# A change to a kernel

A Trainium2 kernel in Tile for eight cores. Each change is traced through the code before it is run; then its result is given, and at the end why.

## The inputs

From the reference program:

~~~python
D_MODEL = 2048
BATCH = 1
SEQ = 512
DEPTH = 1
BRANCH_W = D_MODEL // 2
HEAD_DIM = 128
N_HEADS_A = BRANCH_W // HEAD_DIM
DH_A = HEAD_DIM // 2
DV_A = HEAD_DIM
N_HEADS_B = BRANCH_W // HEAD_DIM
N_KV_B = N_HEADS_B // 4
GROUP_B = N_HEADS_B // N_KV_B
DH_B = HEAD_DIM
ROPE_THETA = 10000.0
GRID_W = 64
Q_BLOCK = 128
EPS = 1e-6
COL_SIZES = (
    N_HEADS_A * 2 * DH_A,
    N_HEADS_A * 2 * DH_A,
    N_HEADS_A * DV_A,
    BRANCH_W,
    N_HEADS_B * DH_B,
    N_KV_B * DH_B,
    N_KV_B * DH_B,
    BRANCH_W,
    D_MODEL,
    D_MODEL,
)
COL_TOTAL = int(sum(COL_SIZES))
SPLIT_POINTS = tuple(int(c) for c in np.cumsum(COL_SIZES)[:-1])
kernel_name = "hybrid_gated_diffattn_axialgqa_block"
_drawn_inputs = setup_float32
def setup_float32(seed: int = 0) -> dict:
    key = jax.random.key(0)
    ks = jax.random.split(key, 16)
    f32 = jnp.float32
    x = jax.random.normal(ks[0], (BATCH, SEQ, D_MODEL), f32)
    norm_g = 1.0 + 0.01 * jax.random.normal(ks[1], (DEPTH, D_MODEL), f32)
    w_in = jax.random.normal(ks[2], (DEPTH, D_MODEL, COL_TOTAL), f32) * D_MODEL ** -0.5
    lambda_q1 = 0.1 * jax.random.normal(ks[3], (DEPTH, DH_A), f32)
    lambda_k1 = 0.1 * jax.random.normal(ks[4], (DEPTH, DH_A), f32)
    lambda_q2 = 0.1 * jax.random.normal(ks[5], (DEPTH, DH_A), f32)
    lambda_k2 = 0.1 * jax.random.normal(ks[6], (DEPTH, DH_A), f32)
    subln_g = 1.0 + 0.01 * jax.random.normal(ks[7], (DEPTH, DV_A), f32)
    q_norm_g = 1.0 + 0.01 * jax.random.normal(ks[8], (DEPTH, DH_B), f32)
    k_norm_g = 1.0 + 0.01 * jax.random.normal(ks[9], (DEPTH, DH_B), f32)
    w_out_a = jax.random.normal(ks[10], (DEPTH, BRANCH_W, D_MODEL), f32) * BRANCH_W ** -0.5
    w_out_b = jax.random.normal(ks[11], (DEPTH, BRANCH_W, D_MODEL), f32) * BRANCH_W ** -0.5
    w_o = jax.random.normal(ks[12], (DEPTH, D_MODEL, D_MODEL), f32) * D_MODEL ** -0.5
    final_g = 1.0 + 0.01 * jax.random.normal(ks[13], (D_MODEL,), f32)
    return {"x": x, "norm_g": norm_g, "w_in": w_in,
            "lambda_q1": lambda_q1, "lambda_k1": lambda_k1,
            "lambda_q2": lambda_q2, "lambda_k2": lambda_k2,
            "subln_g": subln_g, "q_norm_g": q_norm_g, "k_norm_g": k_norm_g,
            "w_out_a": w_out_a, "w_out_b": w_out_b, "w_o": w_o, "final_g": final_g}
def setup_float32(seed=0):
    import zlib
    import numpy as np
    out = dict(_drawn_inputs(seed))
    spreads = {}
    factors = {'norm_g': 8.0,
     'lambda_q1': 8.0,
     'lambda_k1': 5.961,
     'lambda_q2': 8.0,
     'lambda_k2': 2.728,
     'subln_g': 8.0,
     'q_norm_g': 8.0,
     'k_norm_g': 8.0,
     'final_g': 5.551}
    for name, (base, spread) in spreads.items():
        noise = np.random.default_rng([zlib.crc32(name.encode()), seed]).standard_normal(out[name].shape)
        drawn = base * np.exp(spread * noise) if base else spread * noise
        out[name] = __import__('jax').numpy.asarray(drawn.astype(out[name].dtype))
    for name, factor in factors.items():
        out[name] = (out[name] * factor).astype(out[name].dtype)
    return out
def setup_inputs():
    return {k: jnp.asarray(v).astype(jnp.bfloat16) for k, v in setup_float32(0).items()}
~~~

## The kernel

This version passes the check below.

~~~python
import numpy as np
from concourse import mybir
import concourse.bass as bass
from concourse.libnrt import (
    PhysicalAddress,
    get_dma_mask_from_physical,
    logical_to_physical_core_id,
)
from concourse.masks import make_identity
BF = mybir.dt.bfloat16
F16 = mybir.dt.float16
F32 = mybir.dt.float32
I32 = mybir.dt.int32
AF = mybir.ActivationFunctionType
OP = mybir.AluOpType
AX = mybir.AxisListType
EPS = 1e-6
GROUPS = [list(range(8))]
def input_shard_spec():
    return {}
def _tables():
    inv = 1.0 / (10000.0 ** (np.arange(0, 64, 2, dtype=np.float32) / np.float32(64)))
    s = np.arange(512, dtype=np.float32)
    angs = [s[:, None] * inv, np.floor(s / 64)[:, None] * inv, (s % 64)[:, None] * inv]
    cos = np.concatenate([np.concatenate([np.cos(a), np.cos(a)], 1) for a in angs], 1)
    sin = np.concatenate([np.concatenate([-np.sin(a), np.sin(a)], 1) for a in angs], 1)
    both = np.stack([cos, sin], 1).reshape(4, 128, 2, 192).transpose(1, 2, 0, 3)
    return np.ascontiguousarray(both.reshape(128, 2 * 4 * 192)).astype(np.float16)
def _kv_tables():
    full = _tables().reshape(128, 2, 4, 192)
    out = np.zeros((8, 128, 514), np.float16)
    for r in range(8):
        if r < 4:
            half = full[:, :, :, 64 + 64 * (r % 2):128 + 64 * (r % 2)]
            out[r, :, 512] = 1
        else:
            half = np.zeros((128, 2, 4, 64), np.float16)
            half[:, 0] = 1
            out[r, :, 513] = 1
        out[r, :, :512] = half.reshape(128, 512)
    return out
def kernel(tc, ins, outs):
    nc = tc.nc
    x, w = ins["x"], ins["w_in"]
    tab = nc.inline_tensor(_tables(), name="ropetab")
    kvtab = nc.inline_tensor(_kv_tables(), name="kvtab")
    out = outs[0]
    pid_sp = nc.sync.partition_id()
    o128 = nc.sync.snap(pid_sp * 128)
    o64 = nc.sync.snap(pid_sp * 64)
    o256 = nc.sync.snap(pid_sp * 256)
    ohalf = nc.sync.snap((pid_sp % 2) * 64)
    g2p = nc.gpsimd.snap((nc.gpsimd.partition_id() // 4) * 2)
    with (
        tc.sbuf_pool(name="sb", bufs=1) as sb,
        tc.psum_pool(name="ps", bufs=1) as ps,
        tc.manual_schedule(
            engines={
                mybir.EngineType.PE, mybir.EngineType.DVE, mybir.EngineType.Activation,
                mybir.EngineType.Pool,
            }
        ),
    ):
        def t(shape, dt, name, bufs=None, tag=None):
            kw = {}
            if bufs:
                kw = dict(bufs=bufs, tag=tag or name)
            return sb.tile(shape, dt, name=name, **kw)
        def acc(name, tag="f"):
            return ps.tile([128, 512], F32, name=name, tag=tag, bufs=2)
        def po(name, shape=(128, 512)):
            return ps.tile(list(shape), F32, name=name, tag="o", bufs=2)
        turn = [0]
        def bank(name, n=None):
            turn[0] = turn[0] + 1 if n is None else n
            return ps.tile([128, 512], F32, name=name, tag=("tp", "kv")[turn[0] % 2], bufs=1)
        def rsqrt_steps(dst, src, n, scale, tagp, eps=None):
            v = t([128, n], F32, tagp + "_v")
            h = t([128, n], F32, tagp + "_h")
            y = t([128, n], F32, tagp + "_y")
            q = t([128, n], F32, tagp + "_q")
            if eps is None:
                nc.vector.tensor_scalar(v[:], src, scale, EPS, op0=OP.mult, op1=OP.add)
            else:
                nc.vector.scalar_tensor_tensor(v[:], src, scale, eps, op0=OP.mult, op1=OP.add)
            yield
            nc.vector.tensor_scalar(
                y[:].bitcast(I32), v[:].bitcast(I32), 1, None, op0=OP.logical_shift_right
            )
            nc.vector.tensor_scalar(h[:], v[:], -0.5, None, op0=OP.mult)
            yield
            nc.vector.tensor_scalar(
                y[:].bitcast(I32), y[:].bitcast(I32), -1.0, float(0x5F3759DF),
                op0=OP.mult, op1=OP.add,
            )
            for it in range(2):
                yield
                nc.vector.tensor_tensor(q[:], y[:], y[:], op=OP.mult)
                yield
                nc.vector.tensor_tensor(q[:], q[:], h[:], op=OP.mult)
                yield
                nc.vector.scalar_tensor_tensor(
                    dst if it == 1 else y[:], q[:], 1.5, y[:], op0=OP.add, op1=OP.mult
                )
        def rsqrt(*args):
            for _ in rsqrt_steps(*args):
                pass
        xt = t([128, 4, 2048], BF, "xt", bufs=1, tag="xm")
        gn16 = t([16, 128], BF, "gn16")
        w1 = t([128, 16, 4, 128], BF, "w1", bufs=1, tag="w1")
        wkv = t([128, 16, 64], BF, "wkv")
        wz = t([128, 16, 2, 128], BF, "wz", bufs=1, tag="wz")
        wg = t([128, 16, 2, 256], BF, "wg", bufs=1, tag="wg")
        rt = t([128, 2, 4, 192], F16, "rt", bufs=1, tag="rt")
        lam4 = t([128, 4, 64], BF, "lam4")
        gq = t([128, 128], BF, "gq")
        gk = t([128, 64], BF, "gk")
        kt = t([128, 514], F16, "kt")
        gs = t([128, 128], BF, "gs")
        gf = t([128, 256], BF, "gf")
        xr = x[0].rearrange("(s p) d -> p s d", p=128)
        wr = w[0].rearrange("(k p) c -> p k c", p=128)
        def load_x(c):
            nc.sync.dma_start(
                out=xt[:, :, c * 256:(c + 1) * 256], in_=xr[:, :, c * 256:(c + 1) * 256]
            )
        def load_gate(j, base, kk, n):
            ks = slice(n * kk, n * kk + n)
            nc.sync.dma_start(out=wg[:, ks, j, :], in_=wr[:, ks, bass.ds(o256 + base, 256)])
        def load_w1(k, n):
            ks = slice(k, k + n)
            for j, base in enumerate((4096, 0, 1024, 2048)):
                nc.sync.dma_start(
                    out=w1[:, ks, j, :], in_=wr[:, ks, bass.ds(o128 + base, 128)]
                )
        load_x(0)
        nc.scalar.dma_start(out=gn16[:], in_=ins["norm_g"][0].rearrange("(k p) -> k p", p=128))
        load_x(1)
        for c in range(8):
            ks = slice(2 * c, 2 * c + 4)
            load_w1(2 * c, 2)
            if c % 2 == 0:
                load_gate(0, 6656, c // 2, 4)
                nc.sync.dma_start(out=wkv[:, ks, :], in_=wr[:, ks, bass.ds(o64 + 5120, 64)])
            if c < 6:
                load_x(c + 2)
            if c == 5:
                nc.sync.dma_start(out=kt[:], in_=kvtab[bass.ds(pid_sp, 1), :, :].rearrange("r p c -> (r p) c"))
                nc.sync.dma_start(
                    out=gk[:], in_=ins["k_norm_g"][0, bass.ds(ohalf, 64)].partition_broadcast(128)
                )
        def load_small():
            nc.scalar.dma_start(out=rt[:], in_=tab[:, :].rearrange("p (a s c) -> p a s c", a=2, s=4))
            for tl, n in ((gq, "q_norm_g"), (gs, "subln_g")):
                nc.scalar.dma_start(out=tl[:], in_=ins[n][0].partition_broadcast(128))
            for j, n in enumerate(("lambda_q1", "lambda_k1", "lambda_q2", "lambda_k2")):
                nc.scalar.dma_start(out=lam4[:, j, :], in_=ins[n][0].partition_broadcast(128))
        for kk in range(2):
            for j, base in enumerate((3072, 5632)):
                ks = slice(8 * kk, 8 * kk + 8)
                nc.sync.dma_start(
                    out=wz[:, ks, j, :], in_=wr[:, ks, bass.ds(o128 + base, 128)]
                )
        idb = t([128, 128], BF, "idb")
        idh = t([128, 128], F16, "idh")
        onesh = t([128, 128], F16, "onesh")
        epst = t([128, 1], F32, "epst")
        nc.vector.memset(epst[:], EPS)
        sqd = t([128, 1], F32, "sqd")
        nc.scalar.activation(sqd[:], epst[:], AF.Tanh)
        warm = t([128, 512], BF, "warm", bufs=1, tag="junk")
        nc.vector.memset(warm[:], 0.0)
        wp = bank("wp")
        for i in range(8):
            nc.tensor.matmul(wp[:], warm[:, 0:128], warm[:], start=True, stop=True)
        make_identity(nc, idb[:])
        fallt = t([128, 4, 8, 129], F32, "fallt")
        nc.gpsimd.memset(fallt[:], 0.0)
        nc.vector.tensor_copy(idh[:], idb[:])
        nc.vector.memset(onesh[:], 1.0)
        xpb = [
            b[:].bitcast(BF).rearrange("p (h s c) -> p h s c", h=2, s=4)[:, 0]
            for b in (bank("xpb0", 0), po("xpb1"), bank("xpb2", 1), acc("xpb3"))
        ]
        nc.tensor.transpose(xpb[1][:, 0, 0:16], gn16[:], idb[0:16, 0:16])
        gT = t([128, 16], F32, "gT")
        nc.vector.tensor_copy(gT[:], xpb[1][:, 0, 0:16])
        xT = t([128, 16, 512], F16, "xT")
        qkv = [acc(f"qkv{s}", "sf"[s % 2]) for s in range(4)]
        kvp = bank("kvp", 1)
        gpa = po("gpa")
        junk = t([128, 512], BF, "junk", bufs=1, tag="junk")
        ss = t([128, 4, 4], F32, "ss")
        def xpose(k):
            xp = xpb[k if k < 4 else k % 2]
            for s in range(4):
                nc.tensor.transpose(xp[:, s, :], xt[:, s, k * 128:(k + 1) * 128], idb[:])
            src = xp.rearrange("p a b -> p (a b)")
            if k < 4 and k % 2:
                nc.scalar.activation(xT[:, k, :], src, AF.Copy, scale=gT[:, k:k + 1])
            else:
                nc.vector.tensor_scalar(xT[:, k, :], src, gT[:, k:k + 1], None, op0=OP.mult)
        def squares(h):
            for s in range(4):
                nc.scalar.activation(
                    junk[:], xt[:, s, h * 512:(h + 1) * 512], AF.Square, accum_out=ss[:, s, h:h + 1]
                )
        def proj_gate(k):
            nc.tensor.matmul(
                gpa[:], wg[:, k, 0, 0:128], xT[:, k, :], start=(k == 0), stop=(k == 15)
            )
        def proj_kv(k, s):
            nc.tensor.matmul(
                kvp[:, s * 64:(s + 1) * 64], xT[:, k, s * 128:(s + 1) * 128], wkv[:, k, :],
                start=(k == 0 and s == 0), stop=(k == 15), skip_group_check=True,
            )
        def proj(k, s):
            nc.tensor.matmul(
                qkv[s][:], xT[:, k, s * 128:(s + 1) * 128], w1[:, k].rearrange("p a b -> p (a b)"),
                start=(k == 0), stop=(k == 15),
            )
        TAIL = 12
        for k in range(4):
            xpose(k)
        for h in range(4):
            squares(h)
            if h == 1:
                load_small()
        done = 4
        for k in range(TAIL):
            for s in range(4):
                proj(k, s)
                if s == 1 and k == 10:
                    xpose(done)
                    done += 1
            proj_gate(k)
            for s in range(4):
                proj_kv(k, s)
            if done < 16:
                xpose(done)
                done += 1
        assert done == 16
        sst = t([128, 4], F32, "sst")
        nc.vector.reduce_sum(sst[:], ss[:], axis=AX.X)
        rstd = t([128, 4], F32, "rstd")
        rsqrt(rstd[:], sst[:], 4, 1.0 / 2048, "rx")
        hrstd = t([128, 4], F32, "hrstd")
        dgr = t([128, 4, 128], F16, "dgr")
        nlam = t([128, 1], F32, "nlam")
        def rest_of_stats():
            nc.vector.tensor_scalar(hrstd[:], rstd[:], 0.5, None, op0=OP.mult)
            for s in range(4):
                nc.vector.tensor_scalar(dgr[:, s, :], idh[:], rstd[:, s:s + 1], None, op0=OP.mult)
            lprod = t([128, 2, 64], F32, "lprod")
            nc.vector.tensor_tensor(lprod[:], lam4[:, 0::2, :], lam4[:, 1::2, :], op=OP.mult)
            nc.vector.reduce_sum(lsum[:], lprod[:], axis=AX.X)
        lsum = t([128, 2], F32, "lsum")
        def lam():
            lexp = t([128, 2], F32, "lexp")
            nc.scalar.activation(lexp[:], lsum[:], AF.Exp)
            nc.vector.scalar_tensor_tensor(
                nlam[:], lexp[:, 1:2], -0.2, lexp[:, 0:1], op0=OP.add, op1=OP.subtract
            )
        tabf = t([128, 2, 4, 384], F16, "tabf")
        tabk = t([128, 2, 4, 64], F16, "tabk")
        def swapped(ap):
            return ap.rearrange("p (b h f) -> p b h f", h=2, f=32)[:, :, ::-1, :]
        def blocks(ap):
            return ap.rearrange("p (b h f) -> p b h f", h=2, f=32)
        gsw = t([128, 128], BF, "gsw")
        flags = t([128, 2], F32, "flags")
        ge = t([128, 64], F32, "ge")
        gesw = t([128, 64], F32, "gesw")
        nc.gpsimd.tensor_copy(flags[:], kt[:, 512:514])
        nc.gpsimd.tensor_scalar(
            ge[:], gk[:], flags[:, 0:1], flags[:, 1:2], op0=OP.mult, op1=OP.add
        )
        nc.gpsimd.tensor_copy(blocks(gesw[:]), swapped(ge[:]))
        for a, gg in ((0, ge), (1, gesw)):
            nc.gpsimd.tensor_tensor(
                tabk[:, a], kt[:, 256 * a:256 * a + 256].rearrange("p (s c) -> p s c", s=4),
                gg[:].unsqueeze(1).to_broadcast([128, 4, 64]), op=OP.mult,
            )
        nc.gpsimd.tensor_copy(blocks(gsw[:]), swapped(gq[:]))
        for a, gg in ((0, gq), (1, gsw)):
            nc.gpsimd.tensor_copy(
                tabf[:, a, :, 128:384].rearrange("p s (b c) -> p s b c", b=4),
                rt[:, a, :, 0:64].unsqueeze(2).to_broadcast([128, 4, 4, 64]),
            )
            nc.gpsimd.tensor_tensor(
                tabf[:, a, :, 0:128], rt[:, a, :, 64:192],
                gg[:].unsqueeze(1).to_broadcast([128, 4, 128]), op=OP.mult,
            )
        wts = t([128, 32, 256], BF, "wts", bufs=1, tag="w1")
        woa, wob, wo = wts[:, 0:8], wts[:, 8:16], wts[:, 16:32]
        def load_out(dst, n, k, m):
            nc.sync.dma_start(
                out=dst[:, k:k + m],
                in_=ins[n][0].rearrange("(k p) c -> p k c", p=128)[:, k:k + m, bass.ds(o256, 256)],
            )
        xres = t([128, 4, 256], BF, "xres")
        kvm = t([128, 256], F16, "kvm")
        kvx = t([128, 264], F16, "kvx")
        kvall = t([128, 8, 264], F16, "kvall")
        oallA = [t([128, 8, 256], BF, f"oallA{h}") for h in range(2)]
        oallB = [t([128, 8, 256], BF, f"oallB{h}") for h in range(2)]
        mallt = t([128, 4, 8, 256], BF, "mallt", bufs=1, tag="xm")
        def send(cc, j, dst, src, local=None):
            inc = cc.remote_dma_broadcast_einops(
                dst, src, remote_sem=cc.sems[j], repeat="R p f -> S p R f", local_sem=local
            )
            cc.wait_inc(cc.sems[j], inc, acquire=[dst])
        X = t([128, 4, 512], F16, "X")
        R = t([128, 4, 384], F16, "R")
        qTA = t([128, 512], F16, "qTA")
        kTA = t([128, 512], F16, "kTA")
        kqTB = t([128, 2, 512], F16, "kqTB")
        kTB, qTB = kqTB[:, 0], kqTB[:, 1]
        ssqk = t([128, 8], F32, "ssqk")
        ssp = t([128, 4], F32, "ssp")
        rqk = t([128, 8], F32, "rqk")
        scq = t([128, 4], F32, "scq")
        ZA = t([128, 4, 128], BF, "ZA")
        ZB = t([128, 4, 128], BF, "ZB")
        thg = t([128, 2, 2, 512], BF, "thg")
        rbc = t([128, 512], F16, "rbc")
        Rq = t([128, 4, 128], F16, "Rq")
        def rope(s):
            nc.scalar.activation(X[:, s, :], qkv[s][:], AF.Copy, scale=rstd[:, s:s + 1])
            t1 = t([128, 384], F16, "t1", bufs=2)
            t2 = t([128, 384], F16, "t2", bufs=2)
            nc.vector.tensor_tensor(t1[:], X[:, s, 0:384], tabf[:, 0, s, :], op=OP.mult)
            nc.vector.tensor_tensor(
                blocks(t2[:]), swapped(X[:, s, 0:384]), blocks(tabf[:, 1, s, :]), op=OP.mult
            )
            nc.vector.tensor_tensor(R[:, s, :], t1[:], t2[:], op=OP.add)
            jq = t([128, 128], F16, "jq", bufs=2)
            nc.scalar.activation(jq[:], X[:, s, 0:128], AF.Square, accum_out=ssqk[:, s:s + 1])
        def halves(b, dt=F16):
            return b[:].bitcast(dt).rearrange("p (h s c) -> p h s c", h=2, s=4)
        def rope_T(s):
            for j in range(2):
                nc.tensor.transpose(rT[j][:, s, :], R[:, s, (j + 1) * 128:(j + 2) * 128], idh[:])
        def flat(ap):
            return ap.rearrange("p a b -> p (a b)")
        later = []
        def z_post(s, zp):
            th_z = t([128, 256], F32, "th_z", bufs=2)
            zs = t([128, 256], F32, "zs", bufs=2)
            za = t([128, 128], F32, "za", bufs=2)
            def one():
                nc.scalar.activation(th_z[:], zp[:, 0:256], AF.Tanh, scale=hrstd[:, s:s + 1])
            def two():
                nc.vector.scalar_tensor_tensor(
                    zs[:], th_z[:], 1.0, zp[:, 0:256], op0=OP.add, op1=OP.mult
                )
                nc.gpsimd.tensor_scalar(ZB[:, s, :], zs[:, 128:256], hrstd[:, s:s + 1], None, op0=OP.mult)
                nc.gpsimd.tensor_scalar(za[:], zs[:, 0:128], hrstd[:, s:s + 1], 0.8, op0=OP.mult, op1=OP.mult)
                nc.gpsimd.tensor_tensor(ZA[:, s, :], za[:], gs[:], op=OP.mult)
            later.append([("A", one), ("D", two)])
        def gate_act(b, c, src):
            gt = t([128, 512], F32, "gt", bufs=2)
            def one():
                nc.vector.tensor_tensor(gt[:], src, rbc[:], op=OP.mult)
            def two():
                nc.scalar.activation(thg[:, b, c, :], gt[:], AF.Tanh, scale=0.5)
            later.append([("D", one), ("A", two)])
        def run_later(kinds="DADA"):
            for kind in kinds:
                for steps in list(later):
                    if steps[0][0] == kind:
                        steps.pop(0)[1]()
                        if not steps:
                            later.remove(steps)
        def filler():
            used = [0]
            def fill_bank(name):
                while len(later) > 2:
                    later[0].pop(0)[1]()
                    if not later[0]:
                        later.pop(0)
                used[0] += 1
                return bank(name, 1) if used[0] % 3 == 0 else acc(name)
            def z(s):
                zp = fill_bank(f"zp{s}")
                for k in range(16):
                    nc.tensor.matmul(
                        zp[:, 0:256], xT[:, k, s * 128:(s + 1) * 128],
                        wz[:, k].rearrange("p a b -> p (a b)"), start=(k == 0), stop=(k == 15),
                    )
                    if k == 15:
                        z_post(s, zp)
                    yield 1
            def gate(b, c):
                gp = fill_bank(f"gp{b}{c}")
                for k in range(16):
                    nc.tensor.matmul(
                        gp[:], wg[:, k, b, c * 128:(c + 1) * 128], xT[:, k, :],
                        start=(k == 0), stop=(k == 15),
                    )
                    if k == 15:
                        gate_act(b, c, gp[:])
                    yield 2
            yield from gate(0, 1)
            for s in range(4):
                yield from z(s)
            yield from gate(1, 0)
            yield from gate(1, 1)
        FA, FA2, FB, FB2 = (2, 3, 3, 3), (13, 13, 9, 4), (4, 6, 8, 8), (2, 3, 6)
        fillit = filler()
        filled = [0]
        def fill(n):
            while n > 0:
                step = next(fillit, None)
                if step is None:
                    return
                n -= step
                filled[0] += step
        denA = t([128, 4, 2], F32, "denA")
        denB = t([128, 4], F32, "denB")
        vB = t([128, 4, 128], F16, "vB")
        kn = t([128, 4, 128], F16, "kn")
        def a_score(q, h):
            sp = acc(f"sA{q}{h}", "s")
            nc.tensor.matmul(
                sp[:], qTA[64 * h:64 * h + 64, q * 128:(q + 1) * 128],
                kTA[64 * h:64 * h + 64, :], start=True, stop=True,
            )
            return sp
        def row_max(sp):
            nb = t([128, 1], F32, "nb", bufs=4)
            nc.vector.reduce_max(nb[:], sp[:], axis=AX.X, negate=True)
            return nb
        def expo(sp, nb, h, den):
            P = t([128, 512], BF, f"P{h}", bufs=2)
            nc.scalar.activation(P[:], sp[:], AF.Exp, bias=nb[:], accum_out=den)
            return P
        def combine(q, P1, P2):
            c = t([128, 1], F32, "cmb", bufs=2)
            Pc = t([128, 512], BF, "Pc", bufs=2)
            nc.vector.reciprocal(c[:], denA[:, q, 1:2])
            yield
            nc.vector.scalar_tensor_tensor(
                c[:], c[:], nlam[:], denA[:, q, 0:1], op0=OP.mult, op1=OP.mult
            )
            yield
            nc.vector.tensor_scalar(P2[:], P2[:], c[:], None, op0=OP.mult)
            nc.vector.tensor_tensor(Pc[:], P1[:], P2[:], op=OP.add)
            yield Pc
        def pv(o, q, PT, V):
            for kb in range(4):
                nc.tensor.matmul(
                    o[:, q * 128:(q + 1) * 128], PT[:, kb * 128:(kb + 1) * 128], V(kb),
                    start=(kb == 0), stop=(kb == 3),
                )
        def kv_own():
            nc.vector.tensor_tensor(
                kvm[:].rearrange("p (s c) -> p s c", s=4),
                kvp[:, 0:256].rearrange("p (s c) -> p s c", s=4),
                rstd[:].unsqueeze(2).to_broadcast([128, 4, 64]), op=OP.mult,
            )
            for s in range(4):
                jk = t([128, 64], F16, "jk", bufs=2)
                nc.scalar.activation(
                    jk[:], kvm[:, s * 64:(s + 1) * 64], AF.Square, accum_out=ssp[:, s:s + 1]
                )
            k1 = t([128, 256], F16, "k1")
            k2 = t([128, 256], F16, "k2")
            nc.vector.tensor_tensor(k1[:], kvm[:], flat(tabk[:, 0]), op=OP.mult)
            nc.vector.tensor_tensor(blocks(k2[:]), swapped(kvm[:]), blocks(flat(tabk[:, 1])), op=OP.mult)
            nc.vector.tensor_tensor(kvx[:, 0:256], k1[:], k2[:], op=OP.add)
            hi = kvx[:, 256:260].bitcast(BF)
            nc.vector.tensor_copy(hi, ssp[:])
            nc.vector.tensor_tensor(kvx[:, 260:264].bitcast(BF), ssp[:], hi, op=OP.subtract)
        def b_kv_steps():
            nc.gpsimd.tensor_copy(
                vB[:].rearrange("p s (i c) -> p i s c", i=2),
                kvall[:, bass.ds(g2p + 4, 2), 0:256].rearrange("p i (s c) -> p i s c", s=4),
            )
            kst = t([128, 2, 8], BF, "kst")
            nc.gpsimd.tensor_copy(kst[:], kvall[:, bass.ds(g2p, 2), 256:264].bitcast(BF))
            nc.vector.reduce_sum(
                ssqk[:, 4:8], kst[:].rearrange("p i (h s) -> p s (i h)", h=2), axis=AX.X
            )
            yield
            yield from rsqrt_steps(rqk[:], ssqk[:], 8, 1.0 / 128, "rqk")
            yield
            nc.vector.tensor_scalar(scq[:], rqk[:, 0:4], 128.0 ** -0.5, None, op0=OP.mult)
            nc.gpsimd.tensor_tensor(
                kn[:].rearrange("p s (i c) -> p i s c", i=2),
                kvall[:, bass.ds(g2p, 2), 0:256].rearrange("p i (s c) -> p i s c", s=4),
                rqk[:, 4:8].unsqueeze(1).unsqueeze(3).to_broadcast([128, 2, 4, 64]), op=OP.mult,
            )
            nc.gpsimd.tensor_tensor(
                Rq[:], R[:, :, 0:128], scq[:].unsqueeze(2).to_broadcast([128, 4, 128]), op=OP.mult
            )
        def b_qkT():
            pk = halves(pkb)
            for j, src in enumerate((kn, Rq)):
                for s in range(4):
                    nc.tensor.transpose(pk[:, j, s, :], src[:, s, :], idh[:])
            nc.vector.tensor_copy(
                kqTB[:].rearrange("p a b -> p (a b)"), pk.rearrange("p j s c -> p (j s c)")
            )
        def b_score(q):
            sp = acc(f"sB{q}", "s")
            nc.tensor.matmul(sp[:], qTB[:, q * 128:(q + 1) * 128], kTB, start=True, stop=True)
            return sp
        def p_T(name, P):
            pt = halves(bank(name, 0), BF)[:, 0]
            for kb in range(4):
                nc.tensor.transpose(pt[:, kb, :], P[:, kb * 128:(kb + 1) * 128], idb[:])
            return pt
        def b_T(q, PB):
            pt = p_T(f"ptB{q}", PB)
            PT = t([128, 512], BF, "PT", bufs=2)
            nc.vector.tensor_copy(PT[:], flat(pt))
            return PT
        ro = t([128, 4], F32, "ro")
        so = t([128, 4], F32, "so")
        def subln_steps():
            se = t([128, 4], F32, "se")
            nc.gpsimd.tensor_tensor(se[:], denA[:, :, 0], denA[:, :, 0], op=OP.mult)
            nc.gpsimd.tensor_scalar(se[:], se[:], EPS, None, op0=OP.mult)
            yield
            yield from rsqrt_steps(ro[:], so[:], 4, 1.0 / 128, "ro", eps=se[:])
        def o_squares(oA):
            for q in range(4):
                jo = t([128, 128], BF, "jo", bufs=2)
                nc.scalar.activation(
                    jo[:], oA[:, q * 128:(q + 1) * 128], AF.Square, accum_out=so[:, q:q + 1]
                )
        def gate_o(og, q, o, sc, Z):
            nc.vector.scalar_tensor_tensor(
                og[:, q, :], o[:, q * 128:(q + 1) * 128], sc[:, q:q + 1], Z[:, q, :],
                op0=OP.mult, op1=OP.mult,
            )
        def step(it, n):
            for _ in range(n):
                next(it, None)
        def load_late():
            load_out(woa, "w_out_a", 0, 2)
            for kk in range(4):
                load_gate(1, 8704, kk, 4)
            load_out(woa, "w_out_a", 2, 6)
            load_out(wob, "w_out_b", 0, 8)
            load_out(wo, "w_o", 0, 8)
            load_out(wo, "w_o", 8, 8)
            nc.sync.dma_start(out=xres[:], in_=xr[:, :, bass.ds(o256, 256)])
            nc.sync.dma_start(
                out=gf[:], in_=ins["final_g"][bass.ds(o256, 256)].partition_broadcast(128)
            )
        with tc.collective(
            replica_groups=GROUPS,
            shared_outs=[kvall[:], *(o[:] for o in oallA + oallB), mallt[:], fallt[:]], sems=15,
        ) as cc:
            for k in range(TAIL, 16):
                for s in range(4):
                    proj_kv(k, s)
            kv_own()
            send(cc, 0, kvall[:], kvx[:])
            rest_of_stats()
            rbp = bank("rbp", 0)
            for k in range(TAIL, 16):
                proj_gate(k)
            for s in range(4):
                for k in range(TAIL, 16):
                    proj(k, s)
                if s == 3:
                    load_late()
                if s == 1:
                    for i in range(4):
                        nc.tensor.matmul(
                            rbp[:, i * 128:(i + 1) * 128], onesh[:], dgr[:, i, :], start=True, stop=True
                        )
                    rT = [halves(po("rTq"))[:, 0], halves(bank("rTk", 1))[:, 0]]
                rope(s)
                if s == 1:
                    nc.scalar.copy(rbc[:], rbp[:])
                if s == 3:
                    rope_T(0)
            fill(2)
            rope_T(1)
            fill(6)
            rope_T(2)
            fill(7)
            rope_T(3)
            nc.scalar.copy(kTA[:], flat(rT[1]))
            nc.vector.tensor_scalar(qTA[:], flat(rT[0]), 0.125, None, op0=OP.mult)
            lam()
            fill(6)
            sA = [a_score(0, 0), a_score(0, 1)]
            bkv = b_kv_steps()
            step(bkv, 3)
            pkb = po("pk")
            oA = po("oA")
            oB = po("oB")
            vA = lambda kb: X[:, kb, 384:512]
            vBf = lambda kb: vB[:, kb, :]
            run_later("A")
            nb = [row_max(sA[0])]
            step(bkv, 1)
            nb.append(row_max(sA[1]))
            P = [expo(sA[h], nb[h], h, denA[:, 0, h:h + 1]) for h in range(2)]
            gate_act(0, 0, gpa[:])
            run_later("D")
            step(bkv, 4)
            fill(18)
            Pc = [None] * 4
            PTs = [None] * 4
            def a_back(q):
                pt = p_T(f"ptA{q}", Pc[q])
                PTs[q] = t([128, 512], BF, "PT", bufs=2)
                nc.scalar.copy(PTs[q][:], flat(pt))
            def run_combine(q, cmb):
                for Pc[q] in cmb:
                    step(bkv, 1)
            for q in range(4):
                nxt = [a_score(q + 1, h) if q < 3 else b_score(h) for h in range(2)]
                cmb = combine(q, *P)
                next(cmb)
                run_later("A")
                fill(FA[q])
                if q > 0:
                    a_back(q - 1)
                if q == 3:
                    run_combine(q, cmb)
                nbn = [row_max(nxt[0])]
                step(bkv, 1)
                next(cmb, None)
                nbn.append(row_max(nxt[1]))
                step(bkv, 1)
                if q == 2:
                    b_qkT()
                run_combine(q, cmb)
                if q == 3:
                    fill(7)
                    a_back(3)
                if q < 3:
                    P = [expo(nxt[h], nbn[h], h, denA[:, q + 1, h:h + 1]) for h in range(2)]
                else:
                    P = [expo(nxt[h], nbn[h], 0, denB[:, h:h + 1]) for h in range(2)]
                fill(FA2[q])
                if q > 0:
                    pv(oA, q - 1, PTs[q - 1], vA)
                run_later("D")
            ogA = t([128, 4, 128], BF, "ogA")
            ogB = t([128, 4, 128], BF, "ogB")
            oTA = t([128, 2, 256], BF, "oTsA")
            oTB = t([128, 2, 256], BF, "oTsB")
            rdB = t([128, 4], F32, "rdB")
            PTb = [None] * 4
            fill(FB[0])
            pv(oA, 3, PTs[3], vA)
            o_squares(oA)
            sub = subln_steps()
            PTb[0] = b_T(0, P[0])
            sp = [b_score(2)]
            nbs = [row_max(sp[0])]
            P.append(expo(sp[0], nbs[0], 0, denB[:, 2:3]))
            run_later("A")
            fill(FB[1])
            step(sub, 2)
            PTb[1] = b_T(1, P[1])
            step(sub, 2)
            sp.append(b_score(3))
            pv(oB, 0, PTb[0], vBf)
            nbs.append(row_max(sp[1]))
            P.append(expo(sp[1], nbs[1], 0, denB[:, 3:4]))
            step(sub, 1)
            run_later("D")
            step(sub, 100)
            fill(FB[2])
            pv(oB, 1, PTb[1], vBf)
            PTb[2] = b_T(2, P[2])
            def gated(og, oT, o, sc, Z, h):
                for q in (2 * h, 2 * h + 1):
                    gate_o(og, q, o, sc, Z)
            def gathered(p, og, oT, oall, j, h):
                pt = halves(p, BF)[:, 0, 0:2]
                for i in range(2):
                    nc.tensor.transpose(pt[:, i, :], og[:, 2 * h + i, :], idb[:])
                nc.scalar.copy(oT[:, h, :], flat(pt))
                send(cc, j + h, oall[h][:], oT[:, h, :])
            gated(ogA, oTA, oA, ro, ZA, 0)
            fill(FB[3])
            PTb[3] = b_T(3, P[3])
            gated(ogA, oTA, oA, ro, ZA, 1)
            pv(oB, 2, PTb[2], vBf)
            fill(FB2[0])
            gathered(acc("oTA0", "s"), ogA, oTA, oallA, 1, 0)
            fill(FB2[1])
            gathered(acc("oTA1", "s"), ogA, oTA, oallA, 1, 1)
            pv(oB, 3, PTb[3], vBf)
            nc.vector.reciprocal(rdB[:], denB[:])
            gated(ogB, oTB, oB, rdB, ZB, 0)
            gated(ogB, oTB, oB, rdB, ZB, 1)
            fill(FB2[2])
            gathered(bank("oTB0", 0), ogB, oTB, oallB, 3, 0)
            gathered(acc("oTB1", "s"), ogB, oTB, oallB, 3, 1)
            run_later()
            fill(16)
            run_later()
            fill(32)
            run_later()
            fill(1000)
            run_later()
            nc.scalar.activation(sqd[:], epst[:], AF.Sqrt)
            mA, mTs = [], []
            for j in range(2):
                y = acc(f"yA{j}")
                ts = slice(j * 256, (j + 1) * 256)
                for c in range(2):
                    for k in range(8):
                        nc.tensor.matmul(
                            y[:, c * 256:(c + 1) * 256], woa[:, k, c * 128:(c + 1) * 128],
                            oallA[j][:, k, :], start=(k == 0), stop=(k == 7),
                        )
                m = t([128, 2, 256], BF, "mA", bufs=2)
                nc.vector.scalar_tensor_tensor(
                    m[:], thg[:, 0, :, ts], 1.0, y[:].rearrange("p (c s) -> p c s", c=2),
                    op0=OP.add, op1=OP.mult,
                )
                mA.append(m)
            for q in range(4):
                ts = slice(q * 128, (q + 1) * 128)
                y = acc(f"yB{q}", "s") if q < 2 else bank(f"yB{q}", q)
                for c in range(2):
                    for k in range(8):
                        nc.tensor.matmul(
                            y[:, c * 128:(c + 1) * 128], wob[:, k, c * 128:(c + 1) * 128],
                            oallB[q // 2][:, k, (q % 2) * 128:(q % 2 + 1) * 128], start=(k == 0), stop=(k == 7),
                        )
                m = t([128, 2, 128], BF, "mB", bufs=2)
                nc.vector.scalar_tensor_tensor(
                    m[:], thg[:, 1, :, ts], 1.0, y[:, 0:256].rearrange("p (c s) -> p c s", c=2),
                    op0=OP.add, op1=OP.mult,
                )
                mT = t([128, 256], BF, "mT", bufs=4)
                nc.vector.tensor_tensor(
                    mT[:].rearrange("p (c s) -> p c s", c=2),
                    mA[q // 2][:, :, (q % 2) * 128:(q % 2 + 1) * 128], m[:], op=OP.add,
                )
                send(cc, 5 + q, mallt[:, q], mT[:], cc.sems[14])
                mTs.append(mT)
            ots = t([128, 4, 8, 256], BF, "ots", bufs=1, tag="wg")
            def send_to_first(s, fin):
                for arm in tc.SwitchCoreId([mybir.EngineType.Pool], n=512):
                    rank = arm.logical % 8
                    phys = [
                        logical_to_physical_core_id(
                            arm.logical - rank + r, arm.node_id_4, trn_type="TRN2"
                        )
                        for r in range(8)
                    ]
                    masks = [get_dma_mask_from_physical(p, phys[0]) for p in phys[1:]]
                    to = PhysicalAddress.from_phys(phys[0], node_id=arm.node_id_4)
                    if rank > 0:
                        cc.remote_dma(
                            fallt[:, s, rank], fin, remote_sem=cc.sems[9 + s],
                            pid=to.pnc, routing_id=to.rid, dma_engine_mask=masks[rank - 1],
                            local_sem=cc.sems[13],
                        )
                        cc.wait_inc(
                            cc.sems[13], bin(masks[rank - 1]).count("1"),
                            acquire_for_writing=[fin], block_collective=True,
                        )
                    else:
                        cc.wait_inc(
                            cc.sems[9 + s], sum(bin(m).count("1") for m in masks),
                            acquire=[fallt[:, s]],
                        )
            def project_rows(s):
                yo = acc(f"yo{s}")
                for k in range(16):
                    lo = (k % 2) * 128
                    nc.tensor.matmul(
                        yo[:, 0:256], mallt[:, s, k // 2, lo:lo + 128],
                        wo[:, k, :], start=(k == 0), stop=(k == 15),
                    )
                fin = fallt[:, s, 0]
                xn = t([128, 256], F32, "xn", bufs=2)
                jf = t([128, 256], BF, "jf", bufs=2)
                nc.vector.scalar_tensor_tensor(
                    xn[:], yo[:, 0:256], 0.5, xres[:, s, :], op0=OP.mult, op1=OP.add
                )
                nc.scalar.activation(jf[:], xn[:], AF.Square, accum_out=fin[:, 128:129])
                yield
                nc.vector.tensor_tensor(fin[:, 0:128].bitcast(BF), xn[:], gf[:], op=OP.mult)
                send_to_first(s, fin)
                yield
            fs = t([128, 4], F32, "fs")
            fr = t([128, 4], F32, "fr")
            def finish_rows(s):
                fall = fallt[:, s]
                ot = ots[:, s]
                r = fr[:, s:s + 1]
                nc.vector.reduce_sum(fs[:, s:s + 1], fall[:, :, 128], axis=AX.X)
                nc.scalar.activation(r, fs[:, s:s + 1], AF.Sqrt, bias=epst[:], scale=1.0 / 2048)
                yield
                nc.vector.reciprocal(r, r)
                yield
                n = 1 if s == 0 else 2
                for i in range(n):
                    rs = slice(i * 8 // n, (i + 1) * 8 // n)
                    nc.vector.tensor_scalar(ot[:, rs], fall[:, rs, 0:128].bitcast(BF), r, None, op0=OP.mult)
                    yield
            def store_rows(s):
                n = 1 if s == 0 else 2
                for i in range(n):
                    rs = slice(i * 8 // n, (i + 1) * 8 // n)
                    nc.sync.dma_start(
                        out=out[0, s * 128:(s + 1) * 128, i * 2048 // n:(i + 1) * 2048 // n],
                        in_=ots[:, s, rs].rearrange("p r c -> p (r c)"),
                    )
            pr = [project_rows(s) for s in range(4)]
            fi = [finish_rows(s) for s in range(4)]
            for it in (
                pr[0], pr[0], pr[1], pr[1], fi[0], fi[0], fi[0], pr[2], pr[2], fi[1], fi[1], fi[1],
                pr[3], pr[3], fi[2], fi[1], fi[2], fi[2], fi[2], fi[3], fi[3], fi[3], fi[3],
            ):
                next(it)
            cc.wait_inc(
                cc.sems[14], 4 * nc.gpsimd.remote_dma_broadcast_local_sem_inc,
                acquire_for_writing=[m[:] for m in mTs], block_collective=True,
            )
            with tc.If(pid_sp == 0):
                for s in range(4):
                    store_rows(s)
~~~

## The check

Each version is built for the chip and then run in the instruction-level simulator with its race detector on. The run must end, and the outputs must be finite and agree with the reference within bounds. A version can fail by a data race, a semaphore race, a deadlock, NaN or inf, wrong values, a read of memory that it has not written, or a refusal by the build. The simulator fills memory that was never written with NaN and refuses most reads of bytes that still belong to an earlier tile. Tile gives a tile its slot at its first write; tiles of one tag take their slots in the order in which the code first writes them, while other ready work may be reordered; a deadlock over slots is found when the kernel is built.

## Change 1, to the kernel above

~~~diff
--- before.py
+++ after.py
@@ -133,22 +133,28 @@
                 nc.sync.dma_start(
                     out=w1[:, ks, j, :], in_=wr[:, ks, bass.ds(o128 + base, 128)]
                 )
+        def load_wkv(n):
+            ks = slice(4 * n, 4 * n + 4)
+            nc.sync.dma_start(out=wkv[:, ks, :], in_=wr[:, ks, bass.ds(o64 + 5120, 64)])
         load_x(0)
-        nc.scalar.dma_start(out=gn16[:], in_=ins["norm_g"][0].rearrange("(k p) -> k p", p=128))
+        load_w1(0, 2)
         load_x(1)
-        for c in range(8):
-            ks = slice(2 * c, 2 * c + 4)
-            load_w1(2 * c, 2)
-            if c % 2 == 0:
-                load_gate(0, 6656, c // 2, 4)
-                nc.sync.dma_start(out=wkv[:, ks, :], in_=wr[:, ks, bass.ds(o64 + 5120, 64)])
-            if c < 6:
-                load_x(c + 2)
-            if c == 5:
+        for n in range(4):
+            if n < 3:
+                load_gate(0, 6656, n, 4)
+            load_w1(4 * n + 2, 2)
+            if n < 3:
+                load_wkv(n)
+                load_x(2 * n + 2)
+                load_w1(4 * n + 4, 2)
+                load_x(2 * n + 3)
+            if n == 2:
+                load_wkv(3)
                 nc.sync.dma_start(out=kt[:], in_=kvtab[bass.ds(pid_sp, 1), :, :].rearrange("r p c -> (r p) c"))
                 nc.sync.dma_start(
                     out=gk[:], in_=ins["k_norm_g"][0, bass.ds(ohalf, 64)].partition_broadcast(128)
                 )
+        load_gate(0, 6656, 3, 4)
         def load_small():
             nc.scalar.dma_start(out=rt[:], in_=tab[:, :].rearrange("p (a s c) -> p a s c", a=2, s=4))
             for tl, n in ((gq, "q_norm_g"), (gs, "subln_g")):
@@ -174,17 +180,16 @@
         for i in range(8):
             nc.tensor.matmul(wp[:], warm[:, 0:128], warm[:], start=True, stop=True)
         make_identity(nc, idb[:])
+        nc.gpsimd.dma_start(out=gn16[:], in_=ins["norm_g"][0].rearrange("(k p) -> k p", p=128))
         fallt = t([128, 4, 8, 129], F32, "fallt")
         nc.gpsimd.memset(fallt[:], 0.0)
         nc.vector.tensor_copy(idh[:], idb[:])
         nc.vector.memset(onesh[:], 1.0)
         xpb = [
             b[:].bitcast(BF).rearrange("p (h s c) -> p h s c", h=2, s=4)[:, 0]
-            for b in (bank("xpb0", 0), po("xpb1"), bank("xpb2", 1), acc("xpb3"))
+            for b in (bank("xpb0", 0), po("xpb1"), bank("xpb2", 1))
         ]
-        nc.tensor.transpose(xpb[1][:, 0, 0:16], gn16[:], idb[0:16, 0:16])
         gT = t([128, 16], F32, "gT")
-        nc.vector.tensor_copy(gT[:], xpb[1][:, 0, 0:16])
         xT = t([128, 16, 512], F16, "xT")
         qkv = [acc(f"qkv{s}", "sf"[s % 2]) for s in range(4)]
         kvp = bank("kvp", 1)
@@ -192,7 +197,7 @@
         junk = t([128, 512], BF, "junk", bufs=1, tag="junk")
         ss = t([128, 4, 4], F32, "ss")
         def xpose(k):
-            xp = xpb[k if k < 4 else k % 2]
+            xp = xpb[2 if k == 2 else k % 2]
             for s in range(4):
                 nc.tensor.transpose(xp[:, s, :], xt[:, s, k * 128:(k + 1) * 128], idb[:])
             src = xp.rearrange("p a b -> p (a b)")
@@ -220,26 +225,49 @@
                 start=(k == 0), stop=(k == 15),
             )
         TAIL = 12
-        for k in range(4):
-            xpose(k)
-        for h in range(4):
-            squares(h)
-            if h == 1:
-                load_small()
-        done = 4
-        for k in range(TAIL):
-            for s in range(4):
-                proj(k, s)
-                if s == 1 and k == 10:
-                    xpose(done)
-                    done += 1
-            proj_gate(k)
-            for s in range(4):
-                proj_kv(k, s)
-            if done < 16:
-                xpose(done)
-                done += 1
-        assert done == 16
+        def xposes(*ks):
+            for k in ks:
+                xpose(k)
+        def proj_all(*ks):
+            for k in ks:
+                for s in range(4):
+                    proj(k, s)
+        def proj_gates(*ks):
+            for k in ks:
+                proj_gate(k)
+        def proj_kvs(*ks):
+            for k in ks:
+                for s in range(4):
+                    proj_kv(k, s)
+        nc.tensor.transpose(xpb[2][:, 0, 0:16], gn16[:], idb[0:16, 0:16])
+        nc.vector.tensor_copy(gT[:], xpb[2][:, 0, 0:16])
+        xposes(0, 1)
+        squares(0)
+        proj_all(0)
+        xposes(2, 3)
+        squares(1)
+        load_small()
+        proj_all(1)
+        proj_gates(0, 1, 2, 3)
+        proj_all(2)
+        proj_kvs(0, 1, 2, 3)
+        proj_all(3)
+        xposes(4, 5)
+        squares(2)
+        for k in range(4, TAIL):
+            proj_all(k)
+            if 6 <= k < 10:
+                proj_gates(k - 2)
+                proj_kvs(k - 2)
+            elif k >= 10:
+                proj_gates(2 * k - 12, 2 * k - 11)
+                proj_kvs(2 * k - 12, 2 * k - 11)
+            if k < 10:
+                xpose(k + 2)
+            else:
+                xposes(2 * k - 8, 2 * k - 7)
+            if k == 10:
+                squares(3)
         sst = t([128, 4], F32, "sst")
         nc.vector.reduce_sum(sst[:], ss[:], axis=AX.X)
         rstd = t([128, 4], F32, "rstd")
~~~

### Trace

1. Hunks, in order.
   - Loads: `load_wkv(n)` is new. The `for c in range(8)` loop becomes `for n in range(4)` with a different order on SP. Buffers: xt, w1, wg column 0, wkv, kt, gk. The `gn16` load leaves the ScalarE queue.
   - `nc.gpsimd.dma_start(out=gn16[:] ...)` is added after `make_identity`. `xpb3` (tag "f") is gone, so `xpb` has three entries. The gT transpose and copy are moved.
   - `xpose` picks `xpb[2 if k == 2 else k % 2]`.
   - The main loop becomes explicit calls. `gn16` is transposed into xpb[2] (tag "kv") instead of xpb[1] (tag "o"). `squares` and `load_small` are interleaved.

2. Do the loads still cover every byte? Before the loop: x0, w1 0-1, x1.
   - n=0: gate 0 (k 0-3), w1 2-3, wkv 0 (k 0-3), x2, w1 4-5, x3.
   - n=1: gate 1, w1 6-7, wkv 1, x4, w1 8-9, x5.
   - n=2: gate 2, w1 10-11, wkv 2, x6, w1 12-13, x7, wkv 3 (k 12-15), kt, gk.
   - n=3: `load_w1(14, 2)` only; then `load_gate(0, 6656, 3, 4)` gives k 12-15.

   So xt chunks 0-7, w1 0-15, wkv 0-15 and wg[:, :, 0] 0-15 are each written once. Chunk shapes for x, w1, gate and wkv match the old ones. The old wkv slice `slice(2 * c, 2 * c + 4)` at c=0,2,4,6 equals `slice(4 * n, 4 * n + 4)`. Nothing is missing or doubled.

3. Is the new Pool DMA legal? Its source is `norm_g` viewed as [16,128] bf16 and its destination is the [16,128] bf16 tile: no cast, no transpose, SBUF destination. The Trainium skill's DMA page lets plain DMAs issue from GpSimd as SWDGE. There are 16 short rows, so descriptors are few. That page also says only the full completion count means landed, and Tile owns these waits: the PE transpose reads `gn16`, a tracked tile, so it waits for that DMA. On Pool, the neighbours are `make_identity` (writes idb) and the `fallt` memset; neither touches gn16. A VectorE 2-port operation may delay descriptor writing, which costs time only.

   Pool's DMA waits on nothing from PE or DVE, so no cycle begins here.

4. gT now. `nc.tensor.transpose(xpb[2][:, 0, 0:16], gn16[:], idb[0:16, 0:16])` gives [128,16] bf16 from [16,128]: both operands start at partition 0, with an even count and unit step, so 1- or 2-byte pairs land on aligned words. It is followed by `tensor_copy(gT[:], xpb[2][:, 0, 0:16])`. The columns copied are those written. gT is first read in `xposes(0, 1)`, which comes next. No read precedes the write.

5. Tag "kv" has one slot. `wp = bank("wp")` turns `turn` from 0 to 1, so it takes "kv"; then xpb2 (n=1), kvp (n=1), later rTk. First writes in code order: the wp matmuls, the gT transpose, then `proj_kvs(0, 1, 2, 3)`. Is xpb2 used after kvp begins? Its uses are gT and xpose(2) only. xpose(2) stands in `xposes(2, 3)`, before `proj_all(1)` and before `proj_kvs`. For k=14, `k % 2` = 0 gives xpb0, not xpb2. kvp's first matmul therefore waits for the DVE evacuation of xpose(2), whose own input is an earlier PE instruction. No deadlock and no stale use.

6. The other PSUM tags.
   - "o", two slots: xpb1 is first written by xpose(1), then gpa by proj_gate(0); rTq comes in the collective, after xpose(15) has been read.
   - "f": qkv1 then qkv3, which together fill its two slots; no earlier tile is now in the way.
   - "s": qkv0, qkv2.
   - "tp": xpb0 until xpose(14), then rbp.

   Banks: f 2, s 2, o 2, tp 1, kv 1 = 8. The limit holds exactly, as the tag set is unchanged.

7. `xpose` bank reuse by hand: k=0 xpb0, 1 xpb1, 2 xpb2, 3 xpb1, 4 xpb0, 5 xpb1, ..., 14 xpb0, 15 xpb1. For k=3, PE must wait until ScalarE has read xpose(1). ScalarE's order is: Tanh, evacuation of 1, squares(0), evacuation of 3, squares(1), the load_small DMAs. The evacuation of 1 waits for PE's transposes of k=1 and for gT only, and squares(0) waits for x0, x1. PE between them runs `proj_all(0)`, which needs xT[0] (DVE). Every wait points backward, so the loop closes without a cycle. Same-bank overlap between the PE rewrite and the reader is a tracked dependency on the tile.

8. Does each matmul find its xT? xT 0-5 are made before the loop.
   - k=4: proj 4, then xpose 6.
   - k=5: proj 5, xpose 7.
   - k=6: proj 6, gate and kv 4, xpose 8.
   - k=7: proj 7, gate and kv 5, xpose 9.
   - k=9: proj 9, gate and kv 7, xpose 11.
   - k=10: proj 10, gate and kv 8, 9, xposes 12, 13.
   - k=11: proj 11, gate and kv 10, 11, xposes 14, 15.

   proj(11) uses xT[11] from k=9. So `proj`, `proj_gate` and `proj_kv` have each done 0-11 exactly once, and the tail does `range(TAIL, 16)`, 12-15. `proj_all(3)` precedes the loop and the loop starts at 4: no repeat.

9. Accumulation flags. kvp: `start=(k == 0 and s == 0)` clears the whole bank's bits, as the Trainium skill's PSUM page says of `first_mm`; s=1..3 at k=0 then find clear bits and overwrite disjoint columns. In `proj_kvs`, k=0, s=0 is still first, and no transpose enters that bank afterwards (step 5), so the bits are not cleared mid-group. gpa and qkv start at k=0 in banks of their own, with no transpose into them. Sums are over the same k order.

10. Squares. h=0 needs x0, x1; h=1 x2, x3; h=2 x4, x5; h=3 x6, x7. All four are called: h=3 at `k == 10`. ss has columns 0-3 for each s before `reduce_sum(sst[:], ss[:] ...)`. junk shares tag "junk" with warm, which is finished once the eight warm-up matmuls end; PE ran those first. xt's slot ("xm") passes to mallt only after squares(3) and xpose(15), both before the collective block opens.

11. `load_small()` remains on ScalarE, after squares(1). rt, gq, gs and lam4 are read further down, by Pool or DVE. kt and gk are loaded on SP before `flags` is formed. Pool then has gn16, memset, flags, and so on: none of them waits for a load that waits for anything later in Pool.

12. Python names: `load_wkv` is defined before use, `done` is not read later, and no index 3 of `xpb` remains.

13. Weighing: no fault turned up. The riskiest new access is the gT transpose into xpb2, in the single-slot tag "kv" between wp and kvp; it is closed by `xposes(2, 3)` standing before `proj_kvs(0, 1, 2, 3)` and by `2 if k == 2 else k % 2`. The residue is unseen builder behaviour over a plain Pool DMA beside remote DMAs. The forecast is a pass.

Verdict before the run: it passes the check (chance of passing: 90 in 100).

### Result

The version passed the check.

## Why change 1 passed

A near version deadlocked:

~~~text
concourse.bass_interp.DeadlockException: Deadlock detected!
Tile qkv3_209 (needed by I-233, InstMatmult from kernel.py::223) is waiting for a slot of tag 'f' of pool 'ps' (bufs=2); all of that tag's slots are held by qkv1_207, xpb3_203.
Tile wts_464 (needed by I-591, InstDMACopy from kernel.py::325) is waiting for a slot of tag 'w1' of pool 'sb' (bufs=1); all of that tag's slots are held by w1_108.
If the tiles on a line above must be live at the same time, raise bufs= for their tag or give some of them another tag.
Core 0, ins I-234, InstMatmult from kernel.py::202 deadlocked waiting for instruction I-233, InstMatmult from kernel.py::223 to start in instruction I-234
[cut]
~~~

From that version to this one:

~~~diff
--- before.py
+++ after.py
@@ -188,5 +188,5 @@
         xpb = [
             b[:].bitcast(BF).rearrange("p (h s c) -> p h s c", h=2, s=4)[:, 0]
-            for b in (bank("xpb0", 0), po("xpb1"), bank("xpb2", 1), acc("xpb3"))
+            for b in (bank("xpb0", 0), po("xpb1"), bank("xpb2", 1))
         ]
         gT = t([128, 16], F32, "gT")
@@ -198,5 +198,5 @@
         ss = t([128, 4, 4], F32, "ss")
         def xpose(k):
-            xp = xpb[k if k < 4 else k % 2]
+            xp = xpb[2 if k == 2 else k % 2]
             for s in range(4):
                 nc.tensor.transpose(xp[:, s, :], xt[:, s, k * 128:(k + 1) * 128], idb[:])
@@ -240,6 +240,6 @@
                 for s in range(4):
                     proj_kv(k, s)
-        nc.tensor.transpose(xpb[3][:, 0, 0:16], gn16[:], idb[0:16, 0:16])
-        nc.vector.tensor_copy(gT[:], xpb[3][:, 0, 0:16])
+        nc.tensor.transpose(xpb[2][:, 0, 0:16], gn16[:], idb[0:16, 0:16])
+        nc.vector.tensor_copy(gT[:], xpb[2][:, 0, 0:16])
         xposes(0, 1)
         squares(0)
~~~

The easiest break is a PSUM slot on PE. A scratch tile keeps its slot until its last use, and `manual_schedule` lists PE among its engines, so a matmul short of a slot holds the transposes behind it.

The near version put scratch in `acc("xpb3")`, tag 'f', bufs=2. Its order is the gT transpose into `xpb[3]`, then `proj_all(0)`, then `xposes(2, 3)`, whose k=3 uses `xpb[3]` again. In `proj_all(0)`, qkv1 takes the other slot and qkv3 finds none. The message says so: 'f' "held by qkv1_207, xpb3_203", I-233 (the qkv3 matmul) waiting, I-234 behind it, likely xpose(2)'s first transpose. The wts_464 line likely follows: w1_108 still has readers queued.

This version drops that entry, so 'f' serves only qkv1 and qkv3 here. gT and k=2 go to `xpb[2]`, tag "kv", whose next tile kvp is first written in `proj_kvs(0, 1, 2, 3)`, after `xposes(2, 3)`. By `2 if k == 2 else k % 2`, k=3 goes to xpb1, in tag "o", where gpa has the second slot.

The original kernel also had xpb3, but ran xpose 0 to 3 before any `proj`. The rule comes from the message and the check's text on first writes.

The trace in hindsight. Step 6 decided it: tag "f" holds only qkv1 and qkv3, with "no earlier tile is now in the way". Step 5 closes the matching risk in "kv", step 7 the reuse of xpb1.

Step 9 is false in "no transpose enters that bank afterwards": "kv" has one slot, and rTk, which step 5 lists, is transposed into it later. The true fact is that none enters between kvp's first and last matmul, k=0 to k=15; `kv_own()` reads kvp before rTk.

The counts of step 8 stand: projections, gates and kv 0 to 11 once each. The result settles the doubt of step 13 over the Pool DMA for this simulator only; a chip is not run.

To carry over. When work on an in-order PE queue is interleaved, check for each PSUM tag that a scratch tile's last use precedes, in code order, the first write of the tile that needs its slot.
